# A change to a kernel

A Trainium2 kernel in Tile for eight cores. Each change is traced through the code before it is run; then its result is given, and at the end why.

## The reference

~~~python
import math
import jax, jax.numpy as jnp
from jax import lax
import numpy as np
D_MODEL = 1024
BATCH = 1
SEQ = 256
DEPTH = 2
CONV_WIDTH = D_MODEL // 2
CONV_HEAD_DIM = 64
N_CONV_HEADS = CONV_WIDTH // CONV_HEAD_DIM
CONV_K = 3
SSM_WIDTH = D_MODEL - CONV_WIDTH
SSM_GROUP = 16
SSM_GROUPS = SSM_WIDTH // SSM_GROUP
SSM_STATE = 64
MIX_WIDTH = CONV_WIDTH + SSM_WIDTH
IN_COLS = 3 * CONV_WIDTH + SSM_WIDTH
D_FF = ((8 * D_MODEL // 3 + 127) // 128) * 128
PLE_DIM = 256
EPS = 1e-6
DT_MIN = 1e-3
DT_MAX = 1e-1
kernel_name = "hymba_style_conv_s5_macaron_trunk"
def rmsnorm(x, g):
    xf = x.astype(jnp.float32)
    xf = xf * lax.rsqrt(jnp.mean(xf * xf, axis=-1, keepdims=True) + EPS)
    return (xf * g.astype(jnp.float32)).astype(x.dtype)
def swiglu(u, w_gate, w_up, w_down):
    return (jax.nn.silu(u @ w_gate) * (u @ w_up)) @ w_down
def short_conv_group(z_b, z_c, z_v, conv_w, conv_b):
    v = z_c * z_v
    rhs = conv_w.astype(v.dtype)[:, None, :]
    y = lax.conv_general_dilated(
        v, rhs, window_strides=(1,), padding=[(CONV_K - 1, 0)],
        dimension_numbers=("NWC", "WIO", "NWC"), feature_group_count=CONV_WIDTH)
    return z_b * (y + conv_b.astype(v.dtype))
def s5_group(u_s, A_re, A_im, B_re, B_im, C_re, C_im, D, log_dt, glu_w, glu_b):
    f32 = jnp.float32
    bsz, L, _ = u_s.shape
    u = u_s.astype(f32).reshape(bsz, L, SSM_GROUPS, SSM_GROUP)
    ar, ai = A_re.astype(f32), A_im.astype(f32)
    dt = jnp.exp(log_dt.astype(f32))[:, None]
    mag = jnp.exp(ar * dt)
    ph = ai * dt
    lb_re, lb_im = mag * jnp.cos(ph), mag * jnp.sin(ph)
    nr, ni = lb_re - 1.0, lb_im
    den = ar * ar + ai * ai
    f_re = (nr * ar + ni * ai) / den
    f_im = (ni * ar - nr * ai) / den
    br, bi = B_re.astype(f32), B_im.astype(f32)
    bb_re = f_re[..., None] * br - f_im[..., None] * bi
    bb_im = f_re[..., None] * bi + f_im[..., None] * br
    bu_re = jnp.einsum("blgh,gph->blgp", u, bb_re)
    bu_im = jnp.einsum("blgh,gph->blgp", u, bb_im)
    a_re = jnp.broadcast_to(lb_re[None, None], (1, L, SSM_GROUPS, SSM_STATE))
    a_im = jnp.broadcast_to(lb_im[None, None], (1, L, SSM_GROUPS, SSM_STATE))
    def combine(e1, e2):
        a1r, a1i, b1r, b1i = e1
        a2r, a2i, b2r, b2i = e2
        return (a1r * a2r - a1i * a2i,
                a1r * a2i + a1i * a2r,
                a2r * b1r - a2i * b1i + b2r,
                a2r * b1i + a2i * b1r + b2i)
    _, _, h_re, h_im = lax.associative_scan(combine, (a_re, a_im, bu_re, bu_im), axis=1)
    y = (jnp.einsum("blgp,ghp->blgh", h_re, C_re.astype(f32))
         - jnp.einsum("blgp,ghp->blgh", h_im, C_im.astype(f32))
         + D.astype(f32) * u)
    y = y.reshape(bsz, L, SSM_WIDTH)
    zg = jax.nn.gelu(y)
    out = zg * jax.nn.sigmoid(zg @ glu_w.astype(f32) + glu_b.astype(f32))
    return out.astype(u_s.dtype)
def setup_float32(seed: int = 0) -> dict:
    key = jax.random.key(0)
    ks = iter(jax.random.split(key, 40))
    nrm = lambda shape, s: jax.random.normal(next(ks), shape, jnp.float32) * s
    gain = lambda shape: 1.0 + nrm(shape, 0.02)
    n = jnp.arange(SSM_STATE, dtype=jnp.float32)
    log_dt = jax.random.uniform(next(ks), (DEPTH, SSM_GROUPS), jnp.float32,
                                math.log(DT_MIN), math.log(DT_MAX))
    return {
        "x": nrm((BATCH, SEQ, D_MODEL), 1.0),
        "p": nrm((DEPTH, BATCH, SEQ, PLE_DIM), 1.0),
        "ffn1_norm": gain((DEPTH, D_MODEL)),
        "ffn1_w_gate": nrm((DEPTH, D_MODEL, D_FF), D_MODEL ** -0.5),
        "ffn1_w_up": nrm((DEPTH, D_MODEL, D_FF), D_MODEL ** -0.5),
        "ffn1_w_down": nrm((DEPTH, D_FF, D_MODEL), D_FF ** -0.5),
        "mix_norm": gain((DEPTH, D_MODEL)),
        "w_in": nrm((DEPTH, D_MODEL, IN_COLS), D_MODEL ** -0.5),
        "conv_w": nrm((DEPTH, CONV_K, CONV_WIDTH), CONV_K ** -0.5),
        "conv_b": nrm((DEPTH, CONV_WIDTH), 0.02),
        "ssm_A_re": -0.5 + nrm((DEPTH, SSM_GROUPS, SSM_STATE), 0.01),
        "ssm_A_im": math.pi * n + nrm((DEPTH, SSM_GROUPS, SSM_STATE), 0.01),
        "ssm_B_re": nrm((DEPTH, SSM_GROUPS, SSM_STATE, SSM_GROUP), (2 * SSM_GROUP) ** -0.5),
        "ssm_B_im": nrm((DEPTH, SSM_GROUPS, SSM_STATE, SSM_GROUP), (2 * SSM_GROUP) ** -0.5),
        "ssm_C_re": nrm((DEPTH, SSM_GROUPS, SSM_GROUP, SSM_STATE), (2 * SSM_STATE) ** -0.5),
        "ssm_C_im": nrm((DEPTH, SSM_GROUPS, SSM_GROUP, SSM_STATE), (2 * SSM_STATE) ** -0.5),
        "ssm_D": nrm((DEPTH, SSM_GROUPS, SSM_GROUP), 1.0),
        "ssm_log_dt": log_dt,
        "glu_w": nrm((DEPTH, SSM_WIDTH, SSM_WIDTH), SSM_WIDTH ** -0.5),
        "glu_b": nrm((DEPTH, SSM_WIDTH), 0.02),
        "conv_out_norm": gain((DEPTH, CONV_WIDTH)),
        "ssm_out_norm": gain((DEPTH, SSM_WIDTH)),
        "w_out": nrm((DEPTH, MIX_WIDTH, D_MODEL), MIX_WIDTH ** -0.5),
        "ffn2_norm": gain((DEPTH, D_MODEL)),
        "ffn2_w_gate": nrm((DEPTH, D_MODEL, D_FF), D_MODEL ** -0.5),
        "ffn2_w_up": nrm((DEPTH, D_MODEL, D_FF), D_MODEL ** -0.5),
        "ffn2_w_down": nrm((DEPTH, D_FF, D_MODEL), D_FF ** -0.5),
        "ple_norm": gain((DEPTH, D_MODEL)),
        "ple_w_gate": nrm((DEPTH, D_MODEL, D_MODEL), D_MODEL ** -0.5),
        "ple_w_proj": nrm((DEPTH, PLE_DIM, D_MODEL), PLE_DIM ** -0.5),
        "final_norm": gain((D_MODEL,)),
    }
def reference_float32(x, p, ffn1_norm, ffn1_w_gate, ffn1_w_up, ffn1_w_down, mix_norm, w_in,
              conv_w, conv_b, ssm_A_re, ssm_A_im, ssm_B_re, ssm_B_im, ssm_C_re, ssm_C_im,
              ssm_D, ssm_log_dt, glu_w, glu_b, conv_out_norm, ssm_out_norm, w_out,
              ffn2_norm, ffn2_w_gate, ffn2_w_up, ffn2_w_down, ple_norm, ple_w_gate,
              ple_w_proj, final_norm):
    h = x
    for i in range(DEPTH):
        h = h + 0.5 * swiglu(rmsnorm(h, ffn1_norm[i]), ffn1_w_gate[i], ffn1_w_up[i], ffn1_w_down[i])
        z = rmsnorm(h, mix_norm[i]) @ w_in[i]
        z_b = z[..., :CONV_WIDTH]
        z_c = z[..., CONV_WIDTH:2 * CONV_WIDTH]
        z_v = z[..., 2 * CONV_WIDTH:3 * CONV_WIDTH]
        z_s = z[..., 3 * CONV_WIDTH:]
        y_a = short_conv_group(z_b, z_c, z_v, conv_w[i], conv_b[i])
        y_s = s5_group(z_s, ssm_A_re[i], ssm_A_im[i], ssm_B_re[i], ssm_B_im[i],
                       ssm_C_re[i], ssm_C_im[i], ssm_D[i], ssm_log_dt[i], glu_w[i], glu_b[i])
        y = jnp.concatenate([rmsnorm(y_a, conv_out_norm[i]), rmsnorm(y_s, ssm_out_norm[i])], axis=-1)
        h = h + y @ w_out[i]
        h = h + 0.5 * swiglu(rmsnorm(h, ffn2_norm[i]), ffn2_w_gate[i], ffn2_w_up[i], ffn2_w_down[i])
        gate = jax.nn.sigmoid(rmsnorm(h, ple_norm[i]) @ ple_w_gate[i])
        h = h + (p[i] @ ple_w_proj[i]) * gate
    return rmsnorm(h, final_norm)
_drawn_inputs = setup_float32
def setup_float32(seed=0):
    import zlib
    import numpy as np
    out = dict(_drawn_inputs(seed))
    spreads = {}
    factors = {'ffn1_norm': 4.585,
     'conv_b': 4.423,
     'ssm_A_re': 200.0,
     'glu_b': 8.0,
     'conv_out_norm': 19.386,
     'ssm_out_norm': 18.548,
     'ffn2_norm': 7.444,
     'ple_norm': 200.0,
     'final_norm': 21.328,
     'ssm_A_im': 29.952,
     'ssm_B_re': 40.648,
     'ssm_B_im': 41.416,
     'ssm_C_re': 40.936,
     'ssm_C_im': 41.152,
     'ssm_log_dt': 33.232}
    for name, (base, spread) in spreads.items():
        noise = np.random.default_rng([zlib.crc32(name.encode()), seed]).standard_normal(out[name].shape)
        drawn = base * np.exp(spread * noise) if base else spread * noise
        out[name] = __import__('jax').numpy.asarray(drawn.astype(out[name].dtype))
    for name, factor in factors.items():
        out[name] = (out[name] * factor).astype(out[name].dtype)
    return out
def setup_inputs():
    return {k: jnp.asarray(v).astype(jnp.bfloat16) for k, v in setup_float32(0).items()}
def reference(**inputs):
    out = reference_float32(**{k: v.astype(jnp.float32) for k, v in inputs.items()})
    return jax.tree.map(lambda v: v.astype(jnp.bfloat16), out)
~~~

## The kernel

This version passes the check below. Parts that the changes do not touch are left out, as marked.

~~~python
import math
from concourse import mybir
import concourse.bass as bass
BF = mybir.dt.bfloat16
F32 = mybir.dt.float32
I32 = mybir.dt.int32
ALU = mybir.AluOpType
ACTF = mybir.ActivationFunctionType
GROUPS = [list(range(8))]
NG = 2
T = 256
TG = T // NG
# ... lines 13 to 18 stand in the diff
    return {
        "ffn1_w_gate": col, "ffn1_w_up": col, "ffn1_w_down": (None, CORES, None),
        "ffn2_w_gate": col, "ffn2_w_up": col, "ffn2_w_down": (None, CORES, None),
        "ssm_A_re": (None, CORES, None), "ssm_A_im": (None, CORES, None),
        "ssm_B_re": (None, CORES, None, None), "ssm_B_im": (None, CORES, None, None),
        "ssm_C_re": (None, CORES, None, None), "ssm_C_im": (None, CORES, None, None),
# ... lines 25 to 27 left out
def bc(ap, axis, n):
    a = ap.unsqueeze(axis)
    shape = list(a.shape)
    shape[axis] = n
    return a.to_broadcast(shape)
class View:
    def __init__(self, root, shape, ops, dtype):
        self.root, self.shape, self.ops, self.dtype = root, tuple(shape), ops, dtype
    def _with(self, shape, op, dtype=None):
        return View(self.root, shape, self.ops + (op,), dtype or self.dtype)
    def __getitem__(self, ix):
        ix = ix if isinstance(ix, tuple) else (ix,)
        shape = []
# ... lines 41 to 46 left out
    def rearrange(self, pat, **sizes):
        left, right = [[t for t in x.replace("(", " ( ").replace(")", " ) ").split()] for x in pat.split("->")]
        def groups(toks):
            res, cur = [], None
            for t in toks:
                if t == "(":
                    cur = []
                elif t == ")":
                    res.append(cur)
                    cur = None
                elif cur is not None:
                    cur.append(t)
                else:
                    res.append([t])
            return res
        sz = dict(sizes)
        for names, n in zip(groups(left), self.shape):
            known = 1
            for x in names:
                known *= sz.get(x, 1)
            for x in names:
                if x not in sz:
                    sz[x] = n // known
        shape = []
        for names in groups(right):
            n = 1
            for x in names:
                n *= sz[x]
            shape.append(n)
        return self._with(shape, lambda a: a.rearrange(pat, **sizes))
    def unsqueeze(self, axis):
        shape = list(self.shape)
# ... lines 79 to 82 left out
    def bitcast(self, dt):
        return self._with(self.shape, lambda a: a.bitcast(dt), dt)
# ... lines 85 to 96 left out
class Pool:
    def __init__(self, pool, name, bufs):
        self.pool, self.name, self.bufs, self.count = pool, name, bufs, 0
    def tile(self, shape, dt, name, tag=None):
        self.count += 1
        kw = {"tag": tag} if tag else {}
        root = Root(lambda: self.pool.tile(shape, dt, name=name, **kw), "%s.%s.%d" % (self.name, name, self.count),
                    self.name + "." + (tag or name), self.bufs)
        return View(root, shape, (), dt)
class Fixed:
    def __init__(self, tile, name):
        self.t, self.name, self.tag, self.bufs = tile, name, "fixed." + name, 1
    def get(self):
        return self.t
def real(x):
    return x.get() if isinstance(x, View) else x
class Planner:
    class Eng:
        def __init__(self, plan, name, real):
            self.plan, self.name, self.real = plan, name, real
        def __getattr__(self, op):
            real = getattr(self.real, op)
            def call(*a, **k):
                self.plan.add(self.name, op, real, a, k)
            return call
    def __init__(self):
# ... lines 123 to 128 stand in the diff
        for d in list(ap.shape)[1:]:
            n *= d
        return n
    def brk(self):
        self.last_pe = None
    def new_task(self, eng):
        t = dict(i=len(self.tasks), eng=eng, dur=0.0, lat=0.13, fns=[], deps=set(), tiles={}, at=0.0)
        self.tasks.append(t)
        return t
    def touch(self, t, outs_, ins_):
        for ap in ins_:
# ... lines 140 to 143 left out
            self.readers.setdefault(n, set()).add(t["i"])
        for ap in outs_:
# ... lines 146 to 148 left out
            if t["eng"] == "PE":
                t["deps"].update(self.writers.get(n, ()))
            self.writers.setdefault(n, set()).add(t["i"])
        t["deps"].discard(t["i"])
    def add(self, eng, op, fn, a, k):
        aps = [x for x in list(a) + list(k.values()) if isinstance(x, View)]
        out = k["out"] if "out" in k else a[0]
        ins_ = [x for x in aps if x is not out]
        if eng == "PE":
            key = out.root.name
            if self.last_pe is None or self.last_pe[0] != key:
                self.last_pe = (key, self.new_task("PE"))
# ... lines 161 to 164 left out
        else:
            t = self.new_task(eng)
# ... lines 167 to 179 left out
    def run(self, t0):
# ... lines 181 to 192 left out
        ndep = [len(t["deps"]) for t in ts]
# ... lines 194 to 196 left out
        cand = {t["i"] for t in ts if ndep[t["i"]] == 0}
        while cand:
            best = None
            for i in cand:
                t = ts[i]
                st = max(rdy[i], engfree.get(t["eng"], t0))
                ok = True
                for n, tl in t["tiles"].items():
# ... lines 205 to 210 left out
                    st = max(st, min(pool))
                if ok:
                    key = (round(st / 0.06), -cp[i], i)
                    if best is None or key < best[0]:
                        best = (key, st, i)
            assert best is not None, "no task can take its buffers"
            _, st, i = best
            t = ts[i]
            cand.discard(i)
            end = st + t["dur"]
            engfree[t["eng"]] = end
            for n, tl in t["tiles"].items():
                if n not in held:
# ... lines 224 to 229 stand in the diff
                left[n] -= 1
                if left[n] == 0:
                    slots[tl.tag].append(end + 0.13)
            for u in users[i]:
                ndep[u] -= 1
# ... lines 235 to 240 stand in the diff
    V, S, P, PE, SP = nc.vector, nc.scalar, nc.gpsimd, nc.tensor, nc.sync
    pid = SP.partition_id()
    from contextlib import ExitStack
    with ExitStack() as es:
        cst = es.enter_context(tc.sbuf_pool(name="cst", bufs=1))
        wff = es.enter_context(tc.sbuf_pool(name="wff", bufs=2))
        wmx = es.enter_context(tc.sbuf_pool(name="wmx", bufs=2))
        act = es.enter_context(tc.sbuf_pool(name="act", bufs=2))
        prep = es.enter_context(tc.sbuf_pool(name="prep", bufs=1))
# ... lines 250 to 255 stand in the diff
        xrow = cst.tile([32, 1024], BF, name="xrow")
        for g in range(NG):
            SP.dma_start(out=xrow[g * L:(g + 1) * L, :], in_=ins["x"][0, bass.ds(pid * L + g * TG, L), :])
        g1row = cst.tile([8, 128], BF, name="g1row")
        SP.dma_start(out=g1row[:], in_=ins["ffn1_norm"][0, :].rearrange("(k p) -> k p", p=128))
        ident = cst.tile([128, 128], BF, name="ident")
        V.memset(ident[:], 0.0)
        P.affine_select(out=ident[:], in_=ident[:], compare_op=ALU.not_equal, fill=1.0, base=0,
                        pattern=[[-1, 128]], channel_multiplier=1)
        ones = cst.tile([128, 128], BF, name="ones")
        V.memset(ones[:], 1.0)
        rowsA = prep.tile([32, 128], BF, name="rowsA")
        V.memset(rowsA[:], 0.0)
        vt = {}
        clk = [13.2]
        def arrives(t, nbytes):
            clk[0] += nbytes / 330e3
            AVAIL[id(t)] = clk[0] + 1.7
        SSM = {}
        def load_ssm(E, l):
            rowsS = prep.tile([4, 128], BF, name="rowsS%d" % l)
            Bt = prep.tile([128, 2, 2, 16], BF, name="Bt%d" % l)
            Cn = prep.tile([64, 2, 64], BF, name="Cn%d" % l)
            E.dma_start(out=rowsS[0:2, :], in_=ins["ssm_A_re"][l].rearrange("(s g) p -> s (g p)", g=2))
            E.dma_start(out=rowsS[2:4, :], in_=ins["ssm_A_im"][l].rearrange("(s g) p -> s (g p)", g=2))
            for i, nm in enumerate(("ssm_B_re", "ssm_B_im")):
                E.dma_start(out=Bt[:, i], in_=ins[nm][l].rearrange("(s g) p h -> (g p) s h", g=2))
            for i, nm in enumerate(("ssm_C_re", "ssm_C_im")):
                E.dma_start(out=Cn[:, i], in_=ins[nm][l].rearrange("g h p -> (g h) p"))
            if l == 0:
                AVAIL.update({id(rowsS): 13.2, id(Bt): 14.2, id(Cn): 15.2})
            else:
                arrives(Bt, 500000)
                AVAIL.update({id(x): clk[0] + 2 for x in (rowsS, Bt, Cn)})
            SSM[l] = (rowsS, Bt, Cn)
        ldt = prep.tile([4, 2], BF, name="ldt")
        ldtb = prep.tile([4, 2, 64], BF, name="ldtb")
        P.dma_start(out=ldt[:], in_=ins["ssm_log_dt"][:, :].rearrange("l (s g) -> (l s) g", g=2))
        load_ssm(P, 0)
        AVAIL[id(ldt)] = 12.9
        AVAIL.update({id(xrow): 12.7, id(g1row): 12.9, id(rowsA): 15.0})
        S.dma_start(out=rowsA[0:16, :], in_=ins["mix_norm"][:, :].rearrange("l (k p) -> (l k) p", p=128))
        S.dma_start(out=rowsA[16:22, 64:128], in_=ins["conv_w"][:, :, :].rearrange("l k c -> (l k) c"))
        S.dma_start(out=rowsA[22:24, 0:64], in_=ins["conv_b"][:, :])
        S.dma_start(out=rowsA[24:26, 0:64], in_=ins["ssm_D"][:, :, :].rearrange("l g h -> l (g h)"))
        Wd = {}
        def load_ffn(l, nm):
# ... lines 303 to 305 left out
            sg = ins[nm + "_w_gate"][l].rearrange("(k p) f -> p k f", p=128)
            su = ins[nm + "_w_up"][l].rearrange("(k p) f -> p k f", p=128)
            sd = ins[nm + "_w_down"][l]
            for w, src in ((wg, sg), (wu, su)):
                for k in range(0, 8, 4):
                    for pa, pb in ((0, 43), (43, 86), (86, 128)):
                        SP.dma_start(out=w[pa:pb, k:k + 4, :], in_=src[pa:pb, k:k + 4, :])
            for c in range(0, 1024, 512):
                for k in range(2):
                    SP.dma_start(out=wd[:, k, c:c + 512], in_=sd[k * 128:(k + 1) * 128, c:c + 512])
                SP.dma_start(out=wd[0:96, 2, c:c + 512], in_=sd[256:352, c:c + 512])
# ... lines 317 to 321 left out
        rowsB = prep.tile([128, 128], BF, name="rowsB")
        V.memset(rowsB[:], 0.0)
        RB = {}
        r = 0
        for nm in ("ffn1_norm", "ffn2_norm", "ple_norm"):
            SP.dma_start(out=rowsB[r:r + 16, :], in_=ins[nm][:, :].rearrange("l (k p) -> (l k) p", p=128))
            RB[nm] = r
            r += 16
        SP.dma_start(out=rowsB[r:r + 8, :], in_=ins["final_norm"][:].rearrange("(k p) -> k p", p=128))
        RB["final"] = r
        r += 8
        SP.dma_start(out=rowsB[r:r + 16, 0:64], in_=ins["conv_out_norm"][:, :].rearrange("l (k p) -> (l k) p", p=64))
# ... lines 334 to 340 stand in the diff
                for k in (0, 4):
                    SP.dma_start(out=win[:, k:k + 4, dj, :],
                                 in_=ins["w_in"][l, k * 128:k * 128 + 512, bass.ds(pid * 64 + sj * 512, 64)].rearrange(
                                     "(k p) c -> p k c", p=128))
            glu = wmx.tile([128, 8, 512], BF, name="glu")
            gsrc = ins["glu_w"][l].rearrange("(r p) n -> p r n", p=64)
            for rr in range(0, 8, 2):
                SP.dma_start(out=glu[64:128, rr:rr + 2, :], in_=gsrc[:, rr:rr + 2, :])
            gb = wmx.tile([128, 512], BF, name="gb")
            V.memset(gb[64:128], 0.0)
            SP.dma_start(out=gb[64:65, :], in_=ins["glu_b"][l:l + 1, :])
            wo = wmx.tile([128, 8, 1024], BF, name="wo", tag="big")
            for rr in range(8):
                for b in range(2):
                    SP.dma_start(out=wo[b * 64:(b + 1) * 64, rr, :],
                                 in_=ins["w_out"][l, b * 512 + rr * 64:b * 512 + rr * 64 + 64, :])
# ... lines 357 to 360 left out
        def load_ple(l):
            wpg = wmx.tile([128, 8, 1024], BF, name="wpg", tag="big")
            gsrc = ins["ple_w_gate"][l].rearrange("(k p) n -> p k n", p=128)
            for k in range(8):
                for c in range(0, 1024, 512):
                    SP.dma_start(out=wpg[:, k, c:c + 512], in_=gsrc[:, k, c:c + 512])
            wpp = wmx.tile([128, 2, 1024], BF, name="wpp")
            psrc = ins["ple_w_proj"][l].rearrange("(k p) n -> p k n", p=128)
            for k in range(2):
                for c in range(0, 1024, 512):
                    SP.dma_start(out=wpp[:, k, c:c + 512], in_=psrc[:, k, c:c + 512])
# ... lines 372 to 384 stand in the diff
        load_ffn(1, "ffn1")
        load_mix(1)
        load_ffn(1, "ffn2")
        load_ple(1)
        ones2 = cst.tile([128, 128], BF, name="ones2")
        V.memset(ones2[:], 0.0)
        V.memset(ones2[0:64, 0:64], 1.0)
        V.memset(ones2[64:128, 64:128], 1.0)
        e0 = cst.tile([128, 32], BF, name="e0")
        V.memset(e0[64:128], 0.0)
# ... lines 395 to 403 stand in the diff
        KW = [cst.tile([64, 4, 64], BF, name="KW%d" % l) for l in range(2)]
        CW = [cst.tile([128, 3, 64], BF, name="CW%d" % l) for l in range(2)]
        V.memset(CE[0][:], 0.0)
        V.memset(BE[0][:], 0.0)
        nidx = cst.tile([128, 8], F32, name="nidx")
        for n in range(4):
            V.memset(nidx[:, n:n + 1], float(n + 1))
            V.memset(nidx[:, 4 + n:5 + n], (n + 1) * 0.5)
        for g in range(NG):
            for l in range(2):
                v = cst.tile([128, TG + 2], BF, name="v%d_%d" % (g, l))
                V.memset(v[64:128, 0:2], 0.0)
                vt[(l, g)] = v
# ... lines 417 to 422 stand in the diff
        P.iota(ci[:], [[1, 65]], base=0, channel_multiplier=0, allow_small_or_imprecise_dtypes=True)
        plan = Planner()
        V, S, PE = (plan.Eng(plan, n, e) for n, e in (("V", V), ("S", S), ("PE", PE)))
        names = {}
        def wrap(t, shape, dt):
            names[id(t)] = len(names)
            v = View(Fixed(t, "fix%d" % len(names)), shape, (), dt)
            if id(t) in AVAIL:
                plan.avail[v.root.name] = AVAIL[id(t)]
# ... lines 432 to 439 stand in the diff
        SSM = {q: tuple(wrapa(t) for t in x) for q, x in SSM.items()}
# ... lines 441 to 446 stand in the diff
            PE.transpose(pt[:, k, :], xrow[:, k * 128:(k + 1) * 128], ident[0:32, 0:32])
        tg1 = sm.tile([128, 8], BF, name="tg1", tag="yp")
        PE.transpose(tg1[:], g1row[:], ident[0:8, 0:8])
        for g in range(NG):
            hg = cst.tile([128, 8, L], F32, name="h%d" % g)
            V.tensor_copy(hg[:], pt[:, :, g * L:(g + 1) * L])
            h.append(hg)
        g1 = cst.tile([128, 8], F32, name="g1")
        V.tensor_copy(g1[:], tg1[:])
        def xchg(dst, src, stream, lat, **kw):
            def issue():
                with tc.collective(replica_groups=GROUPS, shared_outs=[real(dst)], sems=1, stream=stream) as cc:
# ... lines 459 to 481 stand in the diff
            return xg
        def squares(g, eng=None):
            sq = act.tile([128, 8, L], BF, name="sq")
            if eng is None:
                S.activation(sq[:], h[g][:], ACTF.Square)
            else:
                eng.tensor_tensor(sq[:], h[g][:], h[g][:], ALU.mult)
            return sq
        GT = {}
        def gather_x(g, gn, eng=None):
            xg = gained(g, gn)
            X = act.tile([128, 8, 8, L], BF, name="X%d" % g)
# ... lines 494 to 500 stand in the diff
            GT[g][1] = RS
        def ffn(l, nm, g, first=False):
            wg, wu, wd = Wd[(l, nm)]
            X = GT[g][0]
            hid, gus = [], []
            def gate_up(m):
                mp = 128 if m < 2 else 96
                gu = mm.tile([128, 2, TG], F32, name="mm")
                for i, w in enumerate((wg, wu)):
                    for k in range(8):
                        PE.matmul(gu[0:mp, i, :], w[:, k, m * 128:m * 128 + mp], X[:, :, k, :],
                                  start=(k == 0), stop=(k == 7))
                gus.append(gu)
            def evac(m):
# ... lines 515 to 521 stand in the diff
                V.tensor_tensor(hd[0:mp], gs[0:mp, 1], sl[0:mp], ALU.mult)
                hid.append(hd)
                return sl
            for m in range(3):
                gate_up(m)
                evac(m)
            part = cst.tile([128, 8, 8, L], BF, name="part%d" % g, tag="part%d" % g)
            MB = 256 // TG
            for m2 in range(8 // MB):
                dn = mm.tile([128, MB, TG], F32, name="mm")
                for i in range(MB):
                    m = m2 * MB + i
                    for k in range(3):
                        kp = 128 if k < 2 else 96
                        PE.matmul(dn[:, i, :], wd[0:kp, k, m * 128:(m + 1) * 128], hid[k][0:kp, :],
# ... lines 537 to 541 left out
                else:
                    S.activation(dst, srcv, ACTF.Copy)
            rv = cst.tile([128, 8, 8, L], BF, name="rv%d" % g, tag="rv%d" % g)
            xchg(rv[:], part[:], "g%d" % g, 1.6, rearrange="R p S k i -> S p R k i")
            GT[g] = [rv]
        def ffn_reduce(g):
            rv = GT[g][0]
            rd = rp.tile([128, 8, L], F32, name="rd", tag="rd")
            for r_ in range(8):
                PE.matmul(rd[:].rearrange("p k i -> p (k i)"), ident[:], rv[:, r_].rearrange("p k i -> p (k i)"),
                          start=(r_ == 0), stop=(r_ == 7))
            V.scalar_tensor_tensor(h[g][:], rd[:], 0.5, h[g][:], ALU.mult, ALU.add)
        for g in range(NG):
            gather_x(g, g1[:])
            gather_ss(g)
        for g in range(NG):
            gather_rs(g)
        parA = cst.tile([128, 32], F32, name="parA")
        parB = cst.tile([128, 128], F32, name="parB")
# ... lines 561 to 574 left out
        def prep_layer(l):
            rowsS, Bt, Cn = SSM[l]
            def pt_(shape, nm, dt=F32):
                return prep.tile(shape, dt, name="%s_%d" % (nm, l))
# ... lines 579 to 626 left out
            nr = pt_([128, 2], "nr")
# ... lines 628 to 678 left out
            for t in range(3):
                c = 16 + l * 3 + t
                V.tensor_scalar(CW[l][64:128, t, :], ident[64:128, 64:128], parA[64:128, c:c + 1], None, ALU.mult)
            ang = pt_([128, 2, 65], "ang")
            V.tensor_tensor(ang[:], bc(phn[:, 3], 2, 65), bc(ci[:], 1, 2), ALU.mult)
            angr = reduce_angle(ang, [128, 2, 65], "an")
            ROT[l] = sincos(angr, [128, 2, 65], "rot")
            rt = cst.tile([128, 2, 2, NC + 1], F32, name="rt%d" % l)
            V.memset(rt[:, :, :, 0:1], 0.0)
            for s in range(2):
                S.activation(rt[:, :, s, 1:], mag[:, 3, s:s + 1].unsqueeze(1).to_broadcast([128, 2, NC]), ACTF.Copy)
            ROT[("rho", l)] = rt
            tpc = sm.tile([128, 64], BF, name="tpc", tag="yp")
            PE.transpose(tpc[:], Cn[:].rearrange("p i c -> p (i c)"), ident[0:64, 0:64])
            tpcv = tpc[:].rearrange("p (a g h) -> p a g h", a=2, g=2)
            for gh in range(2):
                for i in range(2):
                    S.activation(CL[gh * 64:(gh + 1) * 64, i, 0], tpcv[i * 64:(i + 1) * 64, :, gh, :], ACTF.Copy)
            cmul(V, CL[:, 0, 1:5], CL[:, 1, 1:5], lr, li, bc(CL[:, 0, 0], 1, 4), bc(CL[:, 1, 0], 1, 4), u[2][:], u[3][:])
            for s in range(2):
                for gh in range(2):
                    ps = slice(gh * 64, gh * 64 + 64)
                    c0 = s * 32 + gh * 16
                    for i in range(2):
                        S.activation(CE[l][ps, s, :, i, c0:16 + c0], CL[ps, i, :, s, :], ACTF.Copy,
                                     scale=1.0 if i == 0 else -1.0)
            kp = rp.tile([64, 4, 64], F32, name="rd", tag="rd")
            n = 0
            for s in range(2):
                for i in range(2):
                    PE.matmul(kp[:], BE[l][:, s, 0, i, :], CE[l][:, s, 0:4, i, :],
                              start=(n == 0), stop=(n == 3))
                    n += 1
            V.scalar_tensor_tensor(KW[l][:, 0, :], ident[0:64, 0:64], parA[0:64, 24 + l:25 + l],
                                   kp[:, 0, :], ALU.mult, ALU.add)
            V.tensor_copy(KW[l][:, 1:4, :], kp[:, 1:4, :])
        V.tensor_copy(ldtb[:], bc(ldt[:], 2, 64))
        tpd = sm.tile([128, 8], BF, name="tps", tag="yp")
        PE.transpose(tpd[:, 0:4], ldtb[:].rearrange("a g p -> a (g p)"), ident[0:4, 0:4])
        dtt = prep.tile([128, 4], F32, name="dtt")
# ... lines 719 to 735 stand in the diff
            win, glu, gb, wo = Wd[(l, "mix")]
            z = mm.tile([128, 2, TG], F32, name="mm")
            for i in range(2):
                for k in range(8):
                    PE.matmul(z[:, i, :], win[:, k, 2 * i:2 * i + 2, :].rearrange("p a b -> p (a b)"), X[:, :, k, :],
                              start=(k == 0), stop=(k == 7))
# ... lines 742 to 749 stand in the diff
                for s in range(2):
                    for j in range(4):
                        PE.matmul(Sp[:, i, s, :], WB[l][s][:, 3 - j, i, :], uv[0:64, j, :], start=(j == 0), stop=(j == 3))
            c0 = g * NC
            stab, ctab = ROT[l]
            p1 = act.tile([128, 2, 2, NC], F32, name="p1")
            p2 = act.tile([128, 2, 2, NC], F32, name="p2")
            V.tensor_tensor(p1[:], Sp[:], bc(ctab[:, :, c0 + 1:c0 + NC + 1], 1, 2), ALU.mult)
            V.tensor_tensor(p2[:], Sp[:], bc(stab[:, :, c0 + 1:c0 + NC + 1], 1, 2), ALU.mult)
            W = act.tile([128, 2, 2, NC + 1], F32, name="W")
            if g == 0:
                V.tensor_copy(W[:, :, :, 0:1], W0[:].unsqueeze(1).unsqueeze(1).to_broadcast([128, 2, 2, 1]))
            else:
                S.activation(W[:, :, :, 0:1], ylast[(l, g - 1)][:, :, :, NC:NC + 1], ACTF.Copy)
            V.tensor_tensor(W[:, 0, :, 1:], p1[:, 0], p2[:, 1], ALU.add)
# ... lines 765 to 767 left out
            V.tensor_tensor_scan(ys[:].rearrange("p i s c -> p (i s c)"), rt[:].rearrange("p i s c -> p (i s c)"),
                                 W[:].rearrange("p i s c -> p (i s c)"), 0.0, ALU.mult, ALU.add)
# ... lines 770 to 773 left out
            V.tensor_tensor(q1[:], yv, bc(ctab[:, :, c0:c0 + NC], 1, 2), ALU.mult)
            V.tensor_tensor(q2[:], yv, bc(stab[:, :, c0:c0 + NC], 1, 2), ALU.mult)
            Xs = act.tile([128, 2, 2, NC], BF, name="Xs")
            V.tensor_tensor(Xs[:, 0], q1[:, 0], q2[:, 1], ALU.subtract)
            V.tensor_tensor(Xs[:, 1], q1[:, 1], q2[:, 0], ALU.add)
            v = vt[(l, g)]
            if g > 0:
                S.activation(v[64:128, 0:2], vt[(l, g - 1)][64:128, TG:TG + 2], ACTF.Copy)
            V.tensor_tensor(v[64:128, 2:TG + 2], zv[64:128], u[64:128], ALU.mult)
            yc = sm.tile([128, TG], F32, name="yc")
            for t in range(3):
                PE.matmul(yc[0:64], CW[l][64:128, t, :], v[64:128, t:t + TG], start=(t == 0), stop=(t == 2))
            Y = act.tile([128, 8, L], BF, name="Y")
            Yf = Y[:].rearrange("p s i -> p (s i)")
            V.scalar_tensor_tensor(Yf[0:64], yc[0:64], parA[0:64, 22 + l:23 + l], zv[0:64], ALU.add, ALU.mult)
            yp = sm.tile([128, TG], F32, name="yp")
            ypv = yp[:].rearrange("p (c j) -> p c j", j=4)
            uc = u[:].rearrange("p (c j) -> p c j", j=4)
            for lag in range(4):
                PE.matmul(ypv[64:128, :, lag:4], KW[l][:, lag, :], uc[0:64, :, 0:4 - lag], start=(lag == 0), stop=False,
                          skip_group_check=True)
            plan.brk()
            for j in range(4):
                for i in range(2):
                    for s in range(2):
                        PE.matmul(ypv[64:128, :, j], CE[l][:, s, j + 1, i, :], Xs[:, i, s, :], start=False,
                                  stop=(j == 3 and i == 1 and s == 1), skip_group_check=True)
            gs2 = act.tile([128, TG], F32, name="gs2")
            S.activation(gs2[64:128], yp[64:128], ACTF.Square)
            V.scalar_tensor_tensor(gs2[64:128], gs2[64:128], 1.0 / 0.044715, yp[64:128], ALU.add, ALU.mult)
            S.activation(gs2[64:128], gs2[64:128], ACTF.Tanh, scale=0.044715 * math.sqrt(2 / math.pi))
            V.scalar_tensor_tensor(Yf[64:128], gs2[64:128], 1.0, yp[64:128], ALU.add, ALU.mult)
            Gt = act.tile([128, 8, L], BF, name="Gt%d" % g)
            xchg(Gt[:], Y[:], "g%d" % g, 1.5, rearrange="R p S i -> S p R i")
            q = rp.tile([128, 4, L], F32, name="rd", tag="rd")
            for a in range(4):
                PE.matmul(q[:, a, :], gb[64:128, a * 128:(a + 1) * 128], e0[64:128, 0:L], start=True, stop=False)
                for r_ in range(8):
                    PE.matmul(q[:, a, :], glu[64:128, r_, a * 128:(a + 1) * 128], Gt[64:128, r_, :], start=False, stop=(r_ == 7))
            tq = act.tile([128, 4, L], F32, name="tq")
            S.activation(tq[:], q[:], ACTF.Tanh, scale=0.25)
            Z = act.tile([128, 8, L], BF, name="Z")
            sq = act.tile([128, 8, L], BF, name="sq")
            S.activation(Z[0:64], Gt[0:64], ACTF.Copy)
            V.scalar_tensor_tensor(Z[64:128, 0::2], tq[0:64], 1.0, Gt[64:128, 0::2], ALU.add, ALU.mult)
            V.scalar_tensor_tensor(Z[64:128, 1::2], tq[64:128], 1.0, Gt[64:128, 1::2], ALU.add, ALU.mult)
# ... lines 820 to 828 stand in the diff
                    PE.matmul(o[:, m, :], wo[:, r_, m * 128:(m + 1) * 128], Zn[:, r_, :], start=(r_ == 0), stop=(r_ == 7))
            V.tensor_tensor(h[g][:], h[g][:], o[:], ALU.add)
        PJ = {}
        def ple_proj(l, g):
            wpg, wpp = Wd[(l, "ple")]
# ... lines 834 to 840 stand in the diff
            PJ[g] = pjs
        def ple(l, g):
            wpg, wpp = Wd[(l, "ple")]
            xn = gained(g, gain("ple_norm", l))
            sq = squares(g)
            o = rp.tile([128, 8, L], F32, name="rd", tag="rd")
            for m in range(8):
                if m == 4:
# ... lines 849 to 857 stand in the diff
        def final(g):
            xf = gained(g, gain("final"))
            sq = squares(g)
# ... lines 861 to 873 stand in the diff
                out=out[0, g * TG:(g + 1) * TG, :].rearrange("(r p) f -> p r f", p=L), in_=real(fin[:])))
        late_params()
        for l in range(2):
            for g in range(NG):
                ffn(l, "ffn1", g)
                ffn_reduce(g)
# ... lines 880 to 884 left out
            for g in range(NG):
# ... lines 886 to 889 left out
            for g in range(NG):
                ple_proj(l, g)
                ffn(l, "ffn2", g)
                ffn_reduce(g)
                ple(l, g)
                if l == 0:
                    gather_x(g, gain("ffn1_norm", 1))
                    gather_ss(g)
# ... lines 898 to 902 stand in the diff
~~~

## The check

Each version is built for the chip and then run in the instruction-level simulator with its race detector on. The run must end, and the outputs must be finite and agree with the reference within bounds. A version can fail by a data race, a semaphore race, a deadlock, NaN or inf, wrong values, a read of memory that it has not written, or a refusal by the build. The simulator fills memory that was never written with NaN and refuses most reads of bytes that still belong to an earlier tile. Tile gives a tile its slot at its first write; tiles of one tag take their slots in the order in which the code first writes them, while other ready work may be reordered; a deadlock over slots is found when the kernel is built.

## Change 1, to the kernel above

~~~diff
--- before.py
+++ after.py
@@ -13,6 +13,10 @@
 L = TG // 8
 NC = TG // 4
 EPS = 1e-6
+RT = 3.8930613786490805e37
+RC = -0.3125 * math.sqrt(RT)
+RK = RC * math.sqrt(1024.0)
+RM = RC * math.sqrt(512.0)
 CORES = ("core_a", "core_b", "hbm")
 def input_shard_spec():
     col = (None, None, CORES)
@@ -123,6 +127,7 @@
         self.tasks = []
         self.writers, self.readers, self.avail = {}, {}, {}
         self.last_pe = None
+        self.filler, self.fill_time, self.pe_end = None, 0.115, 14.0
     @staticmethod
     def free(ap):
         n = 1
@@ -224,6 +229,10 @@
                     pool = slots[tl.tag]
                     pool.remove(min(pool))
                     held.add(n)
+            if t["eng"] == "PE" and self.filler:
+                for _ in range(int((st - self.pe_end) * 0.7 / self.fill_time)):
+                    self.filler()
+                self.pe_end = end
             for f in t["fns"]:
                 f()
             for n, tl in t["tiles"].items():
@@ -235,6 +244,7 @@
                 rdy[u] = max(rdy[u], end + t["lat"])
                 if ndep[u] == 0:
                     cand.add(u)
+        assert not any(ndep), "cyclic tasks"
 def kernel(tc, ins, outs):
     nc = tc.nc
     out = outs[0]
@@ -250,6 +260,7 @@
         mm = es.enter_context(tc.psum_pool(name="mm", bufs=3))
         sm = es.enter_context(tc.psum_pool(name="sm", bufs=1))
         rp = Pool(es.enter_context(tc.psum_pool(name="rp", bufs=2)), "rp", 2)
+        smr = sm
         sm = Pool(sm, "sm", 1)
         mm = Pool(mm, "mm", 3)
         AVAIL = {}
@@ -334,7 +345,7 @@
         SP.dma_start(out=rowsB[r:r + 16, 64:128], in_=ins["ssm_out_norm"][:, :].rearrange("l (k p) -> (l k) p", p=64))
         RB["mixn"] = r
         r += 16
-        AVAIL[id(rowsB)] = clk[0] + 3
+        AVAIL[id(rowsB)] = clk[0] + 4
         def load_mix(l):
             win = wmx.tile([128, 8, 4, 64], BF, name="win")
             for dj, sj in enumerate((3, 1, 0, 2)):
@@ -372,13 +383,11 @@
             arrives(wpg, 1024 * 1024 * 2)
             arrives(wpp, 256 * 1024 * 2)
             Wd[(l, "ple")] = (wpg, wpp)
+        prow = prep.tile([64, 256], BF, name="prow")
+        for g in range(NG):
+            SP.dma_start(out=prow[g * 2 * L:(g + 1) * 2 * L, :], in_=ins["p"][:, 0, bass.ds(pid * L + g * TG, L), :])
+        AVAIL[id(prow)] = clk[0] + 5
         load_mix(0)
-        prow = prep.tile([64, 256], BF, name="prow")
-        for l in range(2):
-            for g in range(NG):
-                SP.dma_start(out=prow[l * 32 + g * L: l * 32 + (g + 1) * L, :],
-                             in_=ins["p"][l, 0, bass.ds(pid * L + g * TG, L), :])
-        AVAIL[id(prow)] = clk[0] + 4
         load_ffn(0, "ffn2")
         load_ssm(SP, 1)
         load_ple(0)
@@ -395,9 +404,15 @@
         V.memset(e0[64:65, :], 2.0)
         halfpi = cst.tile([128, 1], F32, name="halfpi")
         V.memset(halfpi[:], math.pi / 2)
-        scl2 = cst.tile([128, 1], F32, name="scl2")
-        V.memset(scl2[0:64], 1.0 / 512)
-        V.memset(scl2[64:128], 1.0 / 8192)
+        epsr = cst.tile([128, 32], BF, name="epsr")
+        epsm = cst.tile([128, 32], BF, name="epsm")
+        V.memset(epsr[:], 0.0)
+        V.memset(epsm[:], 0.0)
+        for t_, p0, val in ((epsr, 0, 1024 * EPS), (epsm, 0, 512 * EPS), (epsm, 64, 8192 * EPS)):
+            e_ = math.floor(math.log2(val)) - 7
+            hi = math.floor(val / 2.0 ** e_) * 2.0 ** e_
+            V.memset(t_[p0:p0 + 1, :], hi)
+            V.memset(t_[p0 + 32:p0 + 33, :], val - hi)
         CE = [cst.tile([128, 2, 5, 2, 64], BF, name="CE%d" % l) for l in range(2)]
         BE = [prep.tile([128, 2, 4, 2, 64], BF, name="BE%d" % l) for l in range(2)]
         WB = [[cst.tile([64, 4, 2, 128], BF, name="WB%d%d" % (l, q_)) for q_ in range(2)] for l in range(2)]
@@ -417,6 +432,8 @@
         dumm = cst.tile([1, 1], F32, name="dumm")
         V.memset(dumm[:], 0.0)
         dumo = cst.tile([1, 1], F32, name="dumo")
+        zeros = cst.tile([128, 256], BF, name="zeros")
+        V.memset(zeros[:], 0.0)
         W0 = cst.tile([128, 1], F32, name="W0")
         V.memset(W0[:], 0.0)
         ci = prep.tile([128, 65], F32, name="ci")
@@ -432,8 +449,8 @@
             return v
         def wrapa(t):
             return wrap(t, [int(x) for x in t.shape], t.dtype)
-        ident, ones, ones2, e0, halfpi, scl2, nidx, W0, dumm, dumo, xrow, g1row, rowsA, rowsB, prow, ldt, ldtb = [
-            wrapa(t) for t in (ident, ones, ones2, e0, halfpi, scl2, nidx, W0, dumm, dumo, xrow, g1row, rowsA, rowsB, prow, ldt, ldtb)]
+        ident, ones, ones2, e0, halfpi, epsr, epsm, zeros, nidx, W0, dumm, dumo, xrow, g1row, rowsA, rowsB, prow, ldt, ldtb = [
+            wrapa(t) for t in (ident, ones, ones2, e0, halfpi, epsr, epsm, zeros, nidx, W0, dumm, dumo, xrow, g1row, rowsA, rowsB, prow, ldt, ldtb)]
         CE, BE, KW, CW = [[wrapa(t) for t in x] for x in (CE, BE, KW, CW)]
         WB = [[wrapa(t) for t in x] for x in WB]
         Wd = {q: tuple(wrapa(t) for t in x) for q, x in Wd.items()}
@@ -441,6 +458,8 @@
         vt = {q: wrapa(t) for q, t in vt.items()}
         ci = wrapa(ci)
         cst, act, prep, wmx = Pool(cst, "cst", 1), Pool(act, "act", 2), Pool(prep, "prep", 1), Pool(wmx, "wmx", 2)
+        bank = smr.tile([128, 512], F32, name="bank")
+        SS = [View(Fixed(bank[:, g * L:(g + 1) * L], "ss%d" % g), (128, L), (), F32) for g in range(NG)]
         h = []
         pt = sm.tile([128, 8, 32], BF, name="tp", tag="yc")
         for k in range(8):
@@ -459,23 +478,25 @@
                     n = cc.remote_dma_broadcast_einops(real(dst), real(src), remote_sem=cc.sems[0], **kw)
                     cc.wait_inc(cc.sems[0], n, acquire=[real(dst)])
             plan.special("P", 0.1, lat, [dst], [src], issue)
-        def newton(ss, shape, scale, eps):
-            x = act.tile(shape, F32, name="nx")
-            V.tensor_scalar(x[:], ss, scale, eps, ALU.mult, ALU.add)
+        def rsqrt(ss, shape):
             y = act.tile(shape, F32, name="ny")
-            V.tensor_scalar(y[:].bitcast(I32), x[:].bitcast(I32), 1, None, ALU.logical_shift_right)
-            V.tensor_scalar(y[:].bitcast(I32), y[:].bitcast(I32), -1.0, 1597463007.0, ALU.mult, ALU.add)
+            V.tensor_scalar(y[:].bitcast(I32), ss.bitcast(I32), 1, 0x3FFFFFFF, ALU.logical_shift_right, ALU.bitwise_xor)
+            t = act.tile(shape, F32, name="nx")
+            V.scalar_tensor_tensor(t[:], y[:], RT, ss, ALU.mult, ALU.mult)
+            V.tensor_tensor(t[:], t[:], y[:], ALU.mult)
             a = act.tile(shape, F32, name="na")
-            for _ in range(2):
-                V.tensor_tensor(a[:], y[:], y[:], ALU.mult)
-                V.scalar_tensor_tensor(a[:], x[:], -0.5, a[:], ALU.mult, ALU.mult)
-                V.scalar_tensor_tensor(y[:], a[:], 1.5, y[:], ALU.add, ALU.mult)
-            return y
-        def rstd_of(sq, lhs, scale):
-            ss = sm.tile([128, L], F32, name="ss")
+            V.scalar_tensor_tensor(a[:], t[:], -4.2, t[:], ALU.add, ALU.mult)
+            V.scalar_tensor_tensor(a[:], a[:], 7.0, t[:], ALU.add, ALU.mult)
+            r = act.tile(shape, F32, name="nr")
+            V.scalar_tensor_tensor(r[:], a[:], -7.0, y[:], ALU.add, ALU.mult)
+            return r
+        def rstd_of(g, sq, lhs, eps):
+            ss = SS[g]
+            plan.brk()
+            PE.matmul(ss[:], lhs[:], eps[:, 0:L], start=True, stop=False)
             for k in range(8):
-                PE.matmul(ss[:], lhs[:], sq[:, k, :], start=(k == 0), stop=(k == 7))
-            return newton(ss[:], [128, L], scale, EPS)
+                PE.matmul(ss[:], lhs[:], sq[:, k, :], start=False, stop=(k == 7))
+            return rsqrt(ss[:], [128, L])
         def gained(g, gn):
             xg = act.tile([128, 8, L], BF, name="xg%d" % g)
             V.tensor_tensor(xg[:], h[g][:], bc(gn, 2, L), ALU.mult)
@@ -494,7 +515,7 @@
             xchg(X[:], xg[:], "g%d" % g, 1.6, repeat="R p k i -> S p R k i")
             GT[g] = [X, None, squares(g, eng)]
         def gather_ss(g):
-            GT[g][2] = rstd_of(GT[g][2], ones, 1.0 / 1024)
+            GT[g][2] = rstd_of(g, GT[g][2], ones, epsr)
         def gather_rs(g):
             RS = act.tile([128, 8, L], F32, name="RS%d" % g)
             xchg(RS[:], GT[g][2][:], "r%d" % g, 1.5, repeat="R p i -> S p R i")
@@ -515,7 +536,7 @@
                 mp = 128 if m < 2 else 96
                 RSf = bc(GT[g][1][:].rearrange("p r i -> p (r i)"), 1, 2)
                 gs = act.tile([128, 2, TG], BF, name="gs")
-                V.tensor_tensor(gs[0:mp], gus[m][0:mp], RSf[0:mp], ALU.mult)
+                V.scalar_tensor_tensor(gs[0:mp], gus[m][0:mp], RK, RSf[0:mp], ALU.mult, ALU.mult)
                 sl = act.tile([128, TG], BF, name="sl")
                 S.activation(sl[0:mp], gs[0:mp, 0], ACTF.Silu)
                 hd = act.tile([128, TG], BF, name="hd%d_%d" % (g, m))
@@ -719,17 +740,15 @@
         S.activation(dtt[:], tpd[:, 0:4], ACTF.Exp)
         S.activation(dumo[:], dtt[0:1, 0:1], ACTF.Silu)
         prep_layer(0)
-        pT = cst.tile([128, 2, 2, 32], BF, name="pT")
+        pT = cst.tile([128, 2, NG, 2, L], BF, name="pT")
         def late_params():
             tpb = sm.tile([128, 128], BF, name="tpb", tag="yp")
             PE.transpose(tpb[:], rowsB[:], ident[:])
             V.tensor_copy(parB[:], tpb[:])
-            c = RB["mixn"]
-            V.tensor_scalar(parB[64:128, c:c + 16], parB[64:128, c:c + 16], 0.25, None, ALU.mult)
             tpp = sm.tile([128, 2, 64], BF, name="tp", tag="yc")
             for k in range(2):
                 PE.transpose(tpp[:, k, :], prow[:, k * 128:(k + 1) * 128], ident[0:64, 0:64])
-            V.tensor_copy(pT[:].rearrange("p k l t -> p k (l t)"), tpp[:])
+            V.tensor_copy(pT[:].rearrange("p k g l t -> p k (g l t)"), tpp[:])
         ylast = {}
         def mix(l, g):
             X, RS, _ = GT[g]
@@ -742,8 +761,8 @@
             u = act.tile([128, TG], BF, name="u")
             zv = act.tile([128, TG], BF, name="zv")
             RSf = RS[:].rearrange("p r i -> p (r i)")
-            V.tensor_tensor(u[:], z[:, 0], RSf, ALU.mult)
-            V.tensor_tensor(zv[:], z[:, 1], RSf, ALU.mult)
+            V.scalar_tensor_tensor(u[:], z[:, 0], RK, RSf, ALU.mult, ALU.mult)
+            V.scalar_tensor_tensor(zv[:], z[:, 1], RK, RSf, ALU.mult, ALU.mult)
             Sp = rp.tile([128, 2, 2, NC], F32, name="rd", tag="rd")
             uv = u[:].rearrange("p (c j) -> p j c", j=4)
             for i in range(2):
@@ -820,9 +839,9 @@
             V.tensor_tensor(sq[:], Z[:], Z[:], ALU.mult)
             Zg = act.tile([128, 8, L], F32, name="hg")
             V.tensor_tensor(Zg[:], Z[:], bc(gain("mixn", l), 2, L), ALU.mult)
-            rs = rstd_of(sq, ones2, scl2[:, 0:1])
+            rs = rstd_of(g, sq, ones2, epsm)
             Zn = act.tile([128, 8, L], BF, name="Zn")
-            V.tensor_tensor(Zn[:], Zg[:], bc(rs[:], 1, 8), ALU.mult)
+            V.scalar_tensor_tensor(Zn[:], Zg[:], RM, bc(rs[:], 1, 8), ALU.mult, ALU.mult)
             o = rp.tile([128, 8, L], F32, name="rd", tag="rd")
             for m in range(8):
                 for r_ in range(8):
@@ -834,7 +853,7 @@
             pj = sm.tile([128, 8, L], F32, name="yp")
             for m in range(8):
                 for k in range(2):
-                    PE.matmul(pj[:, m, :], wpp[:, k, m * 128:(m + 1) * 128], pT[:, k, l, g * L:(g + 1) * L],
+                    PE.matmul(pj[:, m, :], wpp[:, k, m * 128:(m + 1) * 128], pT[:, k, g, l, :],
                               start=(k == 0), stop=(k == 1))
             pjs = act.tile([128, 8, L], F32, name="pjs%d" % g)
             S.activation(pjs[:], pj[:], ACTF.Copy, scale=0.5)
@@ -849,9 +868,9 @@
                     plan.brk()
                 for k in range(8):
                     PE.matmul(o[:, m, :], wpg[:, k, m * 128:(m + 1) * 128], xn[:, k, :], start=(k == 0), stop=(k == 7))
-            rs = rstd_of(sq, ones, 1.0 / 1024)
+            rs = rstd_of(g, sq, ones, epsr)
             tg = act.tile([128, 8, L], F32, name="tg")
-            V.tensor_tensor(tg[:], o[:], bc(rs[:], 1, 8), ALU.mult)
+            V.scalar_tensor_tensor(tg[:], o[:], RK, bc(rs[:], 1, 8), ALU.mult, ALU.mult)
             S.activation(tg[:], tg[:], ACTF.Tanh, scale=0.5)
             V.scalar_tensor_tensor(tg[:], tg[:], 1.0, PJ[g][:], ALU.add, ALU.mult)
             V.tensor_tensor(h[g][:], h[g][:], tg[:], ALU.add)
@@ -861,13 +880,17 @@
             po = sm.tile([L, 8, 128], BF, name="tp", tag="yc")
             for k in range(8):
                 PE.transpose(po[:, k, :], xf[:, k, :], ident[:])
-            ss = sm.tile([L, 1], F32, name="ss")
+            ss = SS[g][0:L, 0:1]
+            plan.brk()
+            PE.matmul(ss, epsr[:, 0:L], ones[:, 0:1], start=True, stop=False)
             for k in range(8):
-                PE.matmul(ss[:], sq[:, k, :], ones[:, 0:1], start=(k == 0), stop=(k == 7))
-            rs = newton(ss[:], [L, 1], 1.0 / 1024, EPS)
+                PE.matmul(ss, sq[:, k, :], ones[:, 0:1], start=False, stop=(k == 7))
+            rs = rsqrt(ss, [L, 1])
+            rs2 = act.tile([L, 1], F32, name="rs2")
+            V.tensor_scalar(rs2[:], rs[:], RK, None, ALU.mult)
             ot = act.tile([L, 1024], BF, name="ot")
-            V.tensor_scalar(ot[:, 0:512], po[:, 0:4].rearrange("p k c -> p (k c)"), rs[:, 0:1], None, ALU.mult)
-            S.activation(ot[:, 512:1024], po[:, 4:8].rearrange("p k c -> p (k c)"), ACTF.Copy, scale=rs[:, 0:1])
+            V.tensor_scalar(ot[:, 0:512], po[:, 0:4].rearrange("p k c -> p (k c)"), rs2[:, 0:1], None, ALU.mult)
+            S.activation(ot[:, 512:1024], po[:, 4:8].rearrange("p k c -> p (k c)"), ACTF.Copy, scale=rs2[:, 0:1])
             fin = wmx.tile([L, 8, 1024], BF, name="fin", tag="big")
             xchg(fin[:], ot[:], "g%d" % g, 2.0, repeat="R p f -> S p R f")
             plan.special("SP", 0.1, 2.5, [], [fin], lambda: SP.dma_start(
@@ -898,5 +921,9 @@
                     gather_rs(g)
         for g in range(NG):
             final(g)
+        rpe = nc.tensor
+        zr = real(zeros[:])
+        idr = real(ident[:])
+        plan.filler = lambda: rpe.matmul(bank[:, 256:512], idr, zr, start=True, stop=True)
         with tc.manual_schedule(engines={mybir.EngineType.PE, mybir.EngineType.DVE, mybir.EngineType.Activation}):
             plan.run(9.0)
~~~

### Trace

1. Hunks in order.
 - Constants RT, RC, RK, RM.
 - Planner gains `filler`, `fill_time`, `pe_end`; `run` issues fillers before PE tasks and ends with an assert on `ndep`.
 - `smr = sm` keeps the real PSUM pool; AVAIL estimates change.
 - `prow` moves before `load_mix(0)`, with two DMAs and row order (g, l, t).
 - `scl2` leaves; `epsr`, `epsm` [128,32] and `zeros` [128,256] enter and are wrapped.
 - `bank` [128,512] F32 in PSUM with views SS[0], SS[1]; tag "ss" disappears.
 - `newton` becomes `rsqrt`, with act tags ny, nx, na, nr; `rstd_of` takes g and an eps operand.
 - RK or RM multiplies are added in ffn, mix, ple and final; the 0.25 on parB goes; pT becomes [128,2,NG,2,L].
 - The filler writes `bank[:, 256:512]`.

2. PSUM banks. mm has 3 and rp has 2. sm had tags yc, yp and ss, which makes 8. Now sm has yc, yp and bank: 512 × 4 = 2048 bytes, exactly one bank. Both users of the old "ss" tag (`rstd_of`, `final`) were rewritten, so the count remains 8.

3. Do fillers damage an open sum? The filler has `start=True`, and the Trainium skill's PSUM page says this clears bits across the whole bank and the written quadrants, not data. SS[g] lies at columns 0..15 or 16..31 of that bank. `plan.brk()` starts a new PE task, and the eps matmul plus eight k matmuls share the output root, so all nine enter one task. Fillers are issued before `for f in t["fns"]: f()`, so none falls between the nine. The SS[0] and SS[1] groups likewise cannot interleave.

4. A filler may follow a finished ss group and precede its vector read. Bits are cleared then but the bytes stay, and the vector engine reads bytes. The z tile already does this: group i=1 starts in the bank of finished group i=0.

5. Bank collision: PE filler at columns 256.. against a V read of ss. Both are accesses to one tile, `bank`, and Tile orders a same-bank pair of two engines within a tensor. `rpe = nc.tensor` still issues inside the TileContext, so its accesses are tracked. Every such wait points back to an instruction emitted earlier, which leaves no cycle.

6. Planner dependencies on the reused SS[g]. Writes and reads accumulate in `writers` and `readers`, and a PE task takes all previous writers. Could two uses merge into one task and depend on themselves through V? That needs `last_pe[0] == key`; the `plan.brk()` in both `rstd_of` and `final` resets it. The reader part of `touch` is left out. Root names "ss0"/"ss1" do not meet "fix%d".

7. Filler count: with st = 13.5 and pe_end = 14.0, int(-3.04) = -3 and the range is empty. With a gap of 2.0, 1.4/0.115 gives 12. Operands: ident [128,128] and zeros [128,256] in BF, output [128,256] F32. `V.memset(zeros[:], 0.0)` and the ident writes are emitted before planning; the result is finite zeros.

8. rsqrt bits. For positive ss, i>>1 is below 0x40000000, so the xor gives 0x3FFFFFFF − (i>>1). Against 0x5F3759DF the difference is 523721184/2^23 = 62.43, so y ≈ 2^-62.43/√ss and y²·ss ≈ 2^-124.865. RT is 2^124.872, so t lies around 1, within about 8.5%. Both operators are bitwise, where immediates are raw patterns. How the builder encodes 0x3FFFFFFF the Trainium skill does not say; the old code already passed integer 1 to the shift.

9. Polynomial: r = (((t−4.2)t+7)t−7)y. Multiplied by −0.3125 it is −0.3125t³+1.3125t²−2.1875t+2.1875. The cubic Taylor series of t^-1/2 at 1 has coefficients 0.9375+0.375 = 1.3125, −(0.9375+0.75+0.5) = −2.1875 and 2.1875: equal. The remainder 35/128·0.085⁴ is about 1.4e-5. RC·r = 1/√ss, sign included.

10. Range. For ss near 1024, y ≈ 2^-67.4, RT·y ≈ 2^57.5, times ss 2^67.5, times y about 1. RK ≈ −6.2e19 times a PSUM value of tens is 1e21, then times r ≈ 2^-65.7 gives ordinary values. No overflow or subnormal appears, and eps keeps ss above zero.

11. Epsilon. The sum over partitions of epsr is hi at row 0 plus the rest at row 32: 0.001024·2^17 = 134.2, so hi = 134·2^-17, eight bits, exact in BF. For epsm, ones2 separates rows 0/32 from 64/96, giving 512·EPS and 8192·EPS. The memset of 0.0 precedes the row writes. In `final`, lhsT epsr[:,0:16] against ones [128,1] gives [16,1] with the same sum.

12. Scales. Z's lower half is the conv value: √512/√ss. The upper half is four times the value: √8192/4 = √512. RM therefore serves both halves once the 0.25 on parB is removed, and it is removed. RK covers gate/up, u, zv, tg and, through rs2, ot. All consumers of RS visible are multiplied exactly once.

13. Operand legality. `scalar_tensor_tensor(t, y, RT, ss)` has one PSUM input. gs, u and tg have one each (gus, z, o); Zn has none. The [L,1] bitcast read starts on a 4-byte element. rs2 is an F32 [16,1] scalar for both engines.

14. prow. Destination rows g·32..g·32+31 by 256, source [2,16,256] after the integer index. Elements: 8192 each side, but 2-D against 3-D. Would the build refuse? Other printed DMAs match shapes; the source's l and t cannot be merged since l's stride (65536) is not 16 times t's (256). Whether unequal ranks with equal counts and row-major order are accepted is not stated in the Trainium skill. The innermost run of 256 is equal on both sides, so the transfer is well-defined; this remains the open point.

15. Data if accepted: row g·32+l·16+t. pT "p k (g l t)" has 64 columns and `pT[:, k, g, l, :]` picks 16: correct. The transpose reads all 64 rows, all written.

16. Tile lifetimes: r has its own tag nr with two slots, taking the long-lived place of ny, which now dies inside rsqrt. Prep's "nr" lives in another pool. Added SBUF is under 1 KiB; the total cannot be formed.

17. Weighing: no certain fault. The riskiest new access is the filler's `start=True` into the bank that holds SS, closed by issuing fillers only between whole tasks and by `plan.brk()`. The residual doubt is a build refusal at the prow DMA's unequal ranks. The forecast is a pass.

Verdict before the run: it passes the check (chance of passing: 77 in 100).

### Result

The version passed the check.

## Why change 1 passed

A near version gave wrong values:

~~~text
AssertionError: relative error 1.000000e+00 > 2e-2
assert 1.0 < 0.02
~~~

From that version to this one:

~~~diff
--- before.py
+++ after.py
@@ -245,4 +245,5 @@
                 if ndep[u] == 0:
                     cand.add(u)
+        assert not any(ndep), "cyclic tasks"
 def kernel(tc, ins, outs):
     nc = tc.nc
@@ -492,4 +493,5 @@
         def rstd_of(g, sq, lhs, eps):
             ss = SS[g]
+            plan.brk()
             PE.matmul(ss[:], lhs[:], eps[:, 0:L], start=True, stop=False)
             for k in range(8):
@@ -880,4 +882,5 @@
                 PE.transpose(po[:, k, :], xf[:, k, :], ident[:])
             ss = SS[g][0:L, 0:1]
+            plan.brk()
             PE.matmul(ss, epsr[:, 0:L], ones[:, 0:1], start=True, stop=False)
             for k in range(8):
~~~

The easiest place to break is the now persistent `SS[g]`. `add` opens a new PE task only when `self.last_pe` is None or `self.last_pe[0] != key`, and each view keeps its own root name, `ss0` or `ss1`, for the whole plan. In layer 0, `ple` calls `rstd_of(g, sq, ones, epsr)`, then only vector and scalar work and an exchange follow, and `gather_ss(g)` calls `rstd_of` on the same root: the printed lines put no PE call between.

Without `plan.brk()` the two sums join one PE task. Its second half reads squares of the `h[g]` that `ple` updates with the first half's result, so the task waits on itself through V and S. `t["deps"].discard(t["i"])` removes only a direct self-dependence. `while cand:` then ends with tasks unissued, and the near version lacked `assert not any(ndep), "cyclic tasks"`. Everything downstream, `final` included, is silently dropped. The error of exactly 1.0 fits an output left at zero (likely; the message names no task).

`plan.brk()` in `rstd_of` prevents this; the one in `final` follows transposes into `po`, which already change the key. Earlier, `sm.tile` gave each sum a fresh root name through `self.count`. The deciding rule comes from the code's `Planner`.

On a chip. No chip run of this version is shown, and a pass in the simulator leaves that open.

The trace in hindsight. The forecast was right. Step 6 decided it: it asked whether two uses could merge into a task that depends on itself through V, and closed that with `plan.brk()`. It did not name the pair that would merge, `ple` followed by `gather_ss` on the same `g` in layer 0, nor that the loop, without the new assert, would drop tasks silently.

Recounted: 62.43, 2^124.872, the cubic's 1.3125 and 2.1875, 134.2, 12 fillers and eight banks all hold.

The pass settles step 14's doubt about unequal ranks in the `prow` DMA and step 8's about the 0x3FFFFFFF immediate. Step 6 left the unprinted reader part of `touch` open; step 16 could form no total.

To carry over. When a per-call tile becomes one persistent buffer in a planner that merges consecutive calls by output name, look for two successive uses with no other call of that engine between them, and check whether the second depends on the first's result. Check too that the scheduling loop notices tasks it never issued.
